# A change to a kernel

A Trainium2 kernel in Tile. Each change is traced through the code before it is run; then its result is given, and at the end why.

## The inputs

From the reference program:

~~~python
D_MODEL = 1024
BATCH = 1
SEQ = 1024
DEPTH = 1
DEC_BATCH = 8
DEC_SEQ = 4
PAST_LEN = 2048
PAGE_SIZE = 128
N_HEADS = 8
N_KV_HEADS = 2
HEAD_DIM = 64
GQA_GROUP = N_HEADS // N_KV_HEADS
ATTN_WIDTH = N_HEADS * HEAD_DIM
KV_WIDTH = N_KV_HEADS * HEAD_DIM
WINDOW = 128
CHUNK = 128
N_GATE_GROUPS = 4
GMLP_WIDTH = D_MODEL - ATTN_WIDTH
GROUP_CH = GMLP_WIDTH // N_GATE_GROUPS
PROJ_WIDTH = ATTN_WIDTH + 2 * KV_WIDTH + 2 * GMLP_WIDTH
D_FF = 2816
RMS_EPS = 1e-6
FFN_RESIDUAL = 0.5
kernel_name = "hymba_gmlp_swa_sink_macaron_step"
_first_inputs = setup_inputs
_narrow_inputs = setup_inputs
~~~

The reference program's inputs, by name, type and shape:

~~~text
x_prompt: float32 [1, 1024, 1024]
x_sample: float32 [8, 4, 1024]
cache_k: float32 [1, 8, 128, 2, 64]
cache_v: float32 [1, 8, 128, 2, 64]
ffn1_norm: float32 [1, 1024]
ffn1_w_gate: float32 [1, 1024, 2816]
ffn1_w_up: float32 [1, 1024, 2816]
ffn1_w_down: float32 [1, 2816, 1024]
mix_norm: float32 [1, 1024]
w_in: float32 [1, 1024, 1792]
attn_sinks: float32 [1, 8]
gmlp_v_norm: float32 [1, 4, 128]
gmlp_w_spatial: float32 [1, 4, 128, 128]
gmlp_b_spatial: float32 [1, 4, 128]
attn_out_norm: float32 [1, 512]
gmlp_out_norm: float32 [1, 512]
w_out: float32 [1, 1024, 1024]
ffn2_norm: float32 [1, 1024]
ffn2_w_gate: float32 [1, 1024, 2816]
ffn2_w_up: float32 [1, 1024, 2816]
ffn2_w_down: float32 [1, 2816, 1024]
final_norm: float32 [1024]
~~~

## The kernel

This version passes the check below. Parts that the changes do not touch are left out, as marked.

~~~python
from collections import deque
from contextlib import ExitStack
import numpy as np
import concourse.bass as bass
import concourse.tile as tile
from concourse import bacc, mybir
from concourse.bass_utils import run_bass_kernel_spmd
from concourse.masks import make_identity
F32 = mybir.dt.float32
F32R = mybir.dt.float32r
BF16 = mybir.dt.bfloat16
I32 = mybir.dt.int32
AF = mybir.ActivationFunctionType
ALU = mybir.AluOpType
AX = mybir.AxisListType
PSUM = bass.MemoryType.PSUM
D = 1024
NF = 22
NP = 11
NT = 1056
H = 528
PC = 264
T = [H, H]
T0 = [0, H]
HPIECES = [[(h, 0, PC), (h, PC, PC)] for h in range(2)]
DOUBLES = [list(range(p, min(p + 2, NP))) for p in range(0, NP, 2)]
NEG = 1.0e30
RATE = [0.5, 0.67, 0.7, 0.5]
ON_POOL = {0: (), 1: (), 2: (2, 5)}
STEPS = [(1, 5, 0, 2), (1, 0, 1, 1), (1, 2, 1, 1)]
LAT = {"rstd": 9.0, "gate": 14.7, "qk": 8.5, "pt": 2.5, "gelu": 7.2, "squares": 7.6, "sample": 12, "burst": 6.5, "keys": 9.6, "norm": 6.5, "factors": 10}
GELU_A = 0.044715 ** 0.5
GELU_C = 0.7978845608028654
def build(nc, tc, ctx, A):
    dbl = ctx.enter_context(tc.tile_pool(name="dbl", bufs=30))
    gp = ctx.enter_context(tc.tile_pool(name="g", bufs=4))
    wp = ctx.enter_context(tc.tile_pool(name="w", bufs=8))
    cp = ctx.enter_context(tc.tile_pool(name="c", bufs=1))
    tp = ctx.enter_context(tc.tile_pool(name="tmp", bufs=9))
    sp = ctx.enter_context(tc.tile_pool(name="small", bufs=4))
    dram = ctx.enter_context(tc.tile_pool(name="dram", bufs=1, space=bass.MemoryType.DRAM))
    psum = ctx.enter_context(ExitStack())
    def psum_pool(banks):
        nonlocal ps
        psum.close()
        ps = psum.enter_context(tc.tile_pool(name=f"ps{banks}", bufs=8 // banks, space=PSUM, reuse_waits="tile"))
    ps = None
    psum_pool(1)
    V, S, G, PE = nc.vector, nc.scalar, nc.gpsimd, nc.tensor
    load = nc.sync.dma_start
    def dtile(nm, shape=(128, 2, H), dt=F32):
        return dbl.tile(list(shape), dt, tag="d", name=nm)
    def gtile(nm, shape=(128, 2, H)):
        return gp.tile(list(shape), F32, tag="g", name=nm)
    def tmp(nm, dt=F32):
        return tp.tile([128, H], dt, tag="tmp", name=nm)
    def pst(nm):
        return ps.tile([128, 512], F32, tag="ps", name=nm)
    def pst2(nm):
        t = ps.tile([128, 2, 512], F32, tag="ps", name=nm)
        return t[:, :, :PC]
    def halves(x):
        return x.rearrange("p (j n) -> p j n", j=2)
    def small(nm, n=4, p=128):
        return sp.tile([p, n], F32, tag=f"s_{nm}", name=nm, bufs=1 if nm[0] == "s" else 2 if nm[0] == "g" else 3)
    class Quad:
        def __init__(self, nm, n, dt=F32, t=None):
            self.t = t or [dtile(f"{nm}{i}", dt=dt) for i in range(n // 2)]
        def __call__(self, k, o, n):
            return self.t[k // 2][:, k % 2, o:o + n]
    ones = cp.tile([128, 128], F32, name="ones")
    V.memset(ones, 1.0)
    ident = cp.tile([128, 128], F32, name="ident")
    make_identity(nc, ident[:])
    gains = cp.tile([128, 44], F32, name="gains")
    rst = cp.tile([128, NT], F32, name="rst")
    def raw_load(src, n=1024):
        raw = wp.tile([128, 1024], F32, tag="raw", name="raw", bufs=6)
        load(raw[:, :n], src)
        return raw
    def wtile(nm, shape=(128, 2, 512)):
        return wp.tile(list(shape), F32R, tag="w", name=nm)
    def wload(src, lo_on=None):
        raw = raw_load(src)
        hi, lo = wtile("whi", (128, 1024)), wtile("wlo", (128, 1024))
        S.copy(hi, raw)
        (lo_on or V).tensor_sub(lo, raw, hi.bitcast(F32))
        return hi, lo
    def wsplit(src):
        w = wtile("wb")
        S.copy(w[:, 0], src)
        V.tensor_sub(w[:, 1], src, w[:, 0].bitcast(F32))
        return w
    def mm3(p, n, w, xh, xl, ks, o, wcol=lambda k: k * 128):
        last = 3 * len(ks) - 1
        for i, k in enumerate(ks):
            for j, (a, b) in enumerate(((0, xh), (0, xl), (1, xh))):
                c = wcol(k)
                PE.matmul(p[:, :n], lhsT=w[a][:, c:c + 128], rhs=b(k, o, n), start=(3 * i + j == 0), stop=(3 * i + j == last))
    def tiny_rsqrt(a, n):
        b, c = small("gr", 5)[:, :n], small("gt", 5)[:, :n]
        V.tensor_scalar(c.bitcast(I32), a.bitcast(I32), 1, None, op0=ALU.arith_shift_right)
        V.tensor_scalar(b.bitcast(I32), c.bitcast(I32), -1, 0x5F3759DF, op0=ALU.mult, op1=ALU.add)
        for i in range(3):
            V.tensor_mul(c, b, b)
            V.scalar_tensor_tensor(c, c, -0.5, a, op0=ALU.mult, op1=ALU.mult)
            V.scalar_tensor_tensor(a if i == 2 else b, c, 1.5, b, op0=ALU.add, op1=ALU.mult)
    def rstd(acc, o, n, mul, eps, put):
        full, rest = n // 128, n % 128
# ... lines 110 to 129 left out
        yield 1.0, 1
    def squares(acc, x, o, n, first, add=None, on=None):
        s = acc[:, o:o + n] if first else tmp("sq")[:, :n]
        if on is None:
            S.activation(s, x, AF.Square)
        else:
            on.tensor_mul(s, x, x)
        if not first:
            (add or G).tensor_add(acc[:, o:o + n], acc[:, o:o + n], s)
    class Prep:
        def __init__(self, X, g0, plan):
            self.X, self.g0, self.plan = X, g0, plan
            self.hi, self.lo, self.acc = [None] * 2, [None] * 2, [None] * 2
            self.units, self.wait, self.gen, self.known = [0, 0], [[], []], [None] * 2, [False] * 2
        def split(self, h, k):
            n = T[h]
            if self.hi[h] is None:
                self.hi[h] = Quad(f"xh{h}", 8, F32R)
                self.lo[h] = Quad(f"xl{h}", 8, F32R)
            x, hi = self.X[h](k, 0, n), self.hi[h](k, 0, n)
            g = gains[:, self.g0 + k:self.g0 + k + 1]
            i = S.activation(hi, x, AF.Copy, scale=g)
            V.scalar_tensor_tensor(self.lo[h](k, 0, n), x, g, hi.bitcast(F32), op0=ALU.mult, op1=ALU.subtract)
            return i
        def square(self, h, k, add=None, on=None):
            first = self.acc[h] is None
            if first:
                self.acc[h] = tmp("acc")
            squares(self.acc[h], self.X[h](k, 0, T[h]), 0, T[h], first, add, on)
        def chunk(self, h, k):
            self.split(h, k)
            self.square(h, k)
        def evac(self, h, fn):
            self.units[h] += 1
            self.wait[h].append(fn)
            for hh in self.plan.get(sum(self.units), ()):
                if self.gen[hh] is None:
                    self.gen[hh] = self.factors(hh)
                next(self.gen[hh])
            for hh in range(2):
                if self.known[hh]:
                    for f in self.wait[hh]:
                        f()
                    self.wait[hh] = []
        def factors(self, h):
            def put(p, o):
                t = T0[h] + o
                S.copy(rst[:, t:t + p.shape[-1]], p)
            g = rstd(self.acc[h], 0, T[h], 1.0 / D, 1e-6, put)
            yield next(g)
            y = next(g)
            self.known[h] = True
            yield y
    def rs(h, o, n):
        return rst[:, T0[h] + o:T0[h] + o + n]
    class Blocks:
        def __init__(self, src, parts=None):
            self.w, self.src = {}, src
            if parts is None:
                self.r1, self.r2 = raw_load(src[:, :1024]), raw_load(src[:, 1024:])
            else:
                self.r1, self.r2 = (wp.tile([128, 1024], F32, tag="raw", name="raw", bufs=6) for _ in range(2))
                self.load(*parts)
        def load(self, *parts):
            for q in parts:
                load((self.r1, self.r2)[q // 2][:, q % 2 * 512:q % 2 * 512 + 512], self.src[:, q * 512:(q + 1) * 512])
        def plain(self, *which):
            for k in which:
                self.w[k] = wsplit({"22": self.r1[:, :512], "11": self.r1[:, 512:], "21": self.r2[:, :512], "12": self.r2[:, 512:]}[k])
            return self.w
        def first_sums(self):
            a11, a21 = self.r1[:, 512:], self.r2[:, :512]
            s13 = wp.tile([128, 1024], F32, tag="raw", name="s13", bufs=6)
            V.tensor_add(s13.rearrange("p (j n) -> p j n", j=2), self.r1.rearrange("p (j n) -> p j n", j=2), a21.unsqueeze(1).to_broadcast([128, 2, 512]))
            V.tensor_add(a21, s13[:, :512], a11)
            return s13, a21
        def sums(self):
            a22, a11, a21, a12 = self.r1[:, :512], self.r1[:, 512:], self.r2[:, :512], self.r2[:, 512:]
            self.w["a"] = wsplit(a11)
            s13, a21 = self.first_sums()
            self.w["s2"] = wsplit(a21)
            self.w["s1"] = wsplit(s13[:, :512])
            self.w["s3"] = wsplit(s13[:, 512:])
            self.w["12"] = wsplit(a12)
            self.w["22"] = wsplit(a22)
            s4 = tmp("s4")[:, :512]
            V.tensor_add(s4, a21, a12)
            self.w["s4"] = wsplit(s4)
            return self
    def operands(X, g0):
        b = {(i, j): [X[j].t[2 * i + kk] for kk in range(2)] for i in range(2) for j in range(2)}
        out = {}
        def norm(i, j):
            for kk in range(2):
                for c in range(2):
                    x, k = b[i, j][kk][:, c], 4 * i + 2 * kk + c
                    V.scalar_tensor_tensor(x, x, gains[:, g0 + k:g0 + k + 1], rs(j, 0, H), op0=ALU.mult, op1=ALU.mult)
        def split(nm, src):
            out[nm] = []
            for kk in range(2):
                hi, lo = dtile("th", dt=F32R), dtile("tl", dt=F32R)
                S.copy(hi, src[kk])
                V.tensor_sub(lo, src[kk], hi.bitcast(F32))
                out[nm].append((hi, lo))
        def each(f):
            for kk in range(2):
                f(kk)
        b11, b12, b21, b22 = b[0, 0], b[0, 1], b[1, 0], b[1, 1]
        norm(0, 0)
        split("a", b11)
        norm(0, 1)
        each(lambda kk: V.tensor_sub(b11[kk], b11[kk], b12[kk]))
        split("s1", b11)
        norm(1, 1)
        each(lambda kk: V.scalar_tensor_tensor(b11[kk], b11[kk], -1.0, b22[kk], op0=ALU.mult, op1=ALU.subtract))
        split("s2", b11)
        each(lambda kk: V.tensor_sub(b12[kk], b22[kk], b12[kk]))
        split("s3", b12)
        norm(1, 0)
        split("12", b21)
        each(lambda kk: V.scalar_tensor_tensor(b21[kk], b11[kk], -1.0, b21[kk], op0=ALU.mult, op1=ALU.subtract))
        split("22", b21)
        split("s4", b22)
        return out
    ORDER = ["a", "s2", "s3", "s1", "s4", "22", "12"]
    SUMS = [2, 4, 6, 7, 8, 10, 12, 14, 15, 16, 18]
    PLAIN = {"22": 0, "a": 512, "12": 1536}
    def ffn(X, P, wgu, wd, residual, first, done, tail):
        ht = {nm: dram.tile([128, NP, H], F32, name=f"ht_{nm}") for nm in ORDER}
        ws = {nm: dram.tile([128, NP, 512], F32, name=f"ws_{nm}") for nm in ("s1", "s2", "s3", "s4")}
        def put_away(p, ga, gb):
            b11, b12, b21, b22 = ga[:, 1], ga[:, 0], gb[:, 1], gb[:, 0]
            m1, m2, t4 = tmp("m1"), tmp("m2"), tmp("t4")
            V.tensor_sub(m1, b11, b12)
            V.tensor_add(m2, b22, m1)
            V.tensor_sub(t4, m2, b21)
            V.tensor_sub(b12, b22, b12)
            for nm, x in (("a", b11), ("s4", b22), ("12", b21), ("s1", m1), ("s2", m2), ("22", t4), ("s3", b12)):
                load(ht[nm][:, p, :], x)
        plan = deque((nm, q) for nm in ORDER for q in DOUBLES)
        loaded, have = deque(), deque()
        rest = deque((h, i) for j in (0, 2) for h in (1, 0) for i in (j, j + 1))
        def fetch(n):
            for nm, q in [plan.popleft() for _ in range(min(n, len(plan)))]:
                n, p0 = len(q), q[0]
                raw, t = wp.tile([128, 1024], F32, tag="raw", name="raw", bufs=6), dtile("ht")
                src = ws[nm][:, p0:p0 + n, :] if nm in ws else wd[p0:p0 + n, :, PLAIN[nm]:PLAIN[nm] + 512].rearrange("p k n -> k p n")
                tc.keep_in_program_order(load(t[:, :n], ht[nm][:, p0:p0 + n, :]))
                tc.keep_in_program_order(load(raw[:, :n * 512].rearrange("p (a n) -> p a n", a=n), src))
                loaded.append((n, raw, t))
        def split(n):
            for n, raw, t in [loaded.popleft() for _ in range(min(n, len(loaded)))]:
                th, tl = dtile("hh", dt=F32R), dtile("hl", dt=F32R)
                wh, wl = wtile("whi", (128, 1024)), wtile("wlo", (128, 1024))
                S.copy(wh[:, :n * 512], raw[:, :n * 512])
                V.tensor_sub(wl[:, :n * 512], raw[:, :n * 512], wh[:, :n * 512].bitcast(F32))
                S.copy(th[:, :n], t[:, :n])
                V.tensor_sub(tl[:, :n], t[:, :n], th[:, :n].bitcast(F32))
                have.append([((wh, th, i), (wh, tl, i), (wl, th, i)) for i in range(n)])
        def reload():
            if rest:
                h, i = rest.popleft()
                if type(X[h]) is Quad:
                    X[h] = [None] * 4
                X[h][i] = dtile(f"x{h}{i}")
                tc.keep_in_program_order(load(X[h][i], residual(i, h)))
        def sum_down(p):
            b = Blocks(wd[p])
            s13, s2 = b.first_sums()
            s4 = b.r1[:, :512]
            V.tensor_add(s4, s2, b.r2[:, 512:])
            for nm, x in (("s1", s13[:, :512]), ("s3", s13[:, 512:]), ("s2", s2), ("s4", s4)):
                load(ws[nm][:, p, :], x)
        ga, gb = gtile("ga"), gtile("gb")
        raws = [dtile(f"raw_up{i}") for i in range(2)]
        def products(w, h):
            tiles = [(row, j, pst("pg")) for row in range(2) for j in range(2)]
            for k in range(8):
                for row, j, p in tiles:
                    wk, c = w[f"{row + 1}{k // 4 + 1}"], k % 4 * 128
                    for i, (a, b) in enumerate(((0, P.hi), (0, P.lo), (1, P.hi))):
                        PE.matmul(p[:, :PC], lhsT=wk[:, a, c:c + 128], rhs=b[h](k, j * PC, PC), start=(k == 0 and i == 0), stop=(k == 7 and i == 2))
            return [((ga, gb)[row][:, h, j * PC:(j + 1) * PC], raws[row][:, h, j * PC:(j + 1) * PC], j * PC, p[:, :PC]) for row, j, p in tiles]
        def gate(w, h):
            for a, _, o, p in products(w, h):
                src = p
                if not P.known[h]:
                    S.copy(a, p)
                    src = a
                def evac(o=o, a=a, src=src):
                    r = rs(h, o, PC)
                    V.tensor_mul(a, src, r)
                    S.activation(a, a, AF.Silu)
                    V.tensor_mul(a, a, r)
                P.evac(h, evac)
        def up(w, h):
            for a, raw, o, p in products(w, h):
                src = p
                if not P.known[h]:
                    src = raw
                    S.copy(src, p)
                P.evac(h, lambda a=a, src=src: V.tensor_mul(a, src, a))
        for h in range(2):
            gate(first[0], h)
            up(first[1], h)
        pair0 = ga, gb
        psum_pool(2)
        B = operands(X, P.g0)
        units = [(p, m) for p in range(1, NP) for m in range(2)]
        W, st = {}, {}
        def prepare(n):
            if n < len(units):
                W[n] = Blocks(wgu[units[n]]).sums().w
        def mm(ps_, n, nm, start):
            w, b = W[n][nm], B[nm]
            for j in range(2):
                for kk in range(4):
                    for i, (a, c) in enumerate(((0, 0), (0, 1), (1, 0))):
                        PE.matmul(ps_[:, j], lhsT=w[:, a, kk * 128:(kk + 1) * 128], rhs=b[kk // 2][c][:, kk % 2, j * PC:(j + 1) * PC],
                                  start=(start and kk == 0 and i == 0), stop=(kk == 3 and i == 2), skip_group_check=True)
        def keep(nm, p):
            t = tmp(nm)
            S.copy(halves(t), p)
            return t
        def begin(n):
            if n < len(units):
                st[n] = pst2("pa")
                mm(st[n], n, "a", True)
        G_ = {}
        prepare(0)
        begin(0)
        for n, (p, m) in enumerate(units):
            a = st.pop(n)
            s = keep("s", a)
            if m == 0:
                G_[p] = gtile("ga"), gtile("gb")
            ga, gb = G_[p]
            def out(dst, c, t, neg):
                if m == 0:
                    V.tensor_add(halves(dst), c, halves(t))
                    return
                x = tmp("x")
                V.tensor_add(halves(x), c, halves(t))
                if neg:
                    V.scalar_tensor_tensor(dst, x, -1.0, dst, op0=ALU.mult, op1=ALU.mult)
                else:
                    V.tensor_mul(dst, x, dst)
            mm(a, n, "s2", False)
            u = keep("u", a)
            c = pst2("pc")
            mm(c, n, "s1", True)
            mm(a, n, "s3", False)
            v = keep("v", a)
            prepare(n + 1)
            if n == len(units) - 1:
                fetch(2)
            if n == 1:
                put_away(0, *pair0)
            if n in SUMS:
                sum_down(SUMS.index(n))
            out(gb[:, 1], c, v, True)
            b = pst2("pb")
            mm(b, n, "12", True)
            out(ga[:, 0], b, s, False)
            begin(n + 1)
            if n == len(units) - 1:
                split(2)
            mm(a, n, "22", False)
            if m == 0:
                S.activation(halves(gb[:, 0]), a, AF.Silu, scale=-1.0)
                S.activation(gb[:, 1], gb[:, 1], AF.Silu, scale=-1.0)
            else:
                V.scalar_tensor_tensor(halves(gb[:, 0]), a, -1.0, halves(gb[:, 0]), op0=ALU.mult, op1=ALU.mult)
            mm(c, n, "s4", False)
            out(ga[:, 1], c, u, False)
            if m == 0:
                S.activation(ga, ga, AF.Silu)
            else:
                if n == len(units) - 1:
                    fetch(2)
                put_away(p, *G_.pop(p))
            W.pop(n)
        U = [dtile(f"u{i}") for i in range(2)]
        def evacuate(nm, d, p, j0, nj):
            def x(row, h):
                c = 4 * row + d
                return (X[h].t if type(X[h]) is Quad else X[h])[c // 2][:, c % 2, j0 * PC:(j0 + nj) * PC].rearrange("p (j n) -> p j n", j=nj)
            def add(row, col, src, by):
                V.scalar_tensor_tensor(x(row, 2 - col), src, by, x(row, 2 - col), op0=ALU.mult, op1=ALU.add)
                if (nm, row, col) in (("s1", 1, 2), ("s4", 0, 2), ("22", 1, 1), ("12", 0, 1)):
                    done(2 - col, j0, nj, 4 * row + d)
            p = p[:, :nj]
            u = halves(U[d // 2][:, d % 2])
            if nm == "a":
                S.copy(u, p)
                add(0, 1, p, 0.5)
            elif nm == "s2":
                V.tensor_sub(u, u, p)
                add(0, 2, u, 0.5)
            elif nm == "s3":
                V.tensor_add(u, u, p)
                add(1, 1, u, -0.5)
                add(1, 2, u, -0.5)
            elif nm == "s1":
                add(1, 2, p, -0.5)
                add(0, 2, p, 0.5)
            else:
                add(*{"s4": (0, 2, p, 0.5), "22": (1, 1, p, -0.5), "12": (0, 1, p, 0.5)}[nm])
        for nm in ORDER:
            late = tail and nm == ORDER[-1]
            if nm == "s1":
                X[:] = [Quad(f"x{h}", 8, t=X[h]) for h in range(2)]
            sizes = [1, 1, 4] if late else [1, 1, 1, 1, 2]
            for bi, size in enumerate(sizes):
                while (plan or loaded) and len(have) < size + 2 and len(have) < 4:
                    split(1)
                    fetch(1)
                    reload()
                ops = [o for _ in range(size) for o in have.popleft()]
                if bi == 0:
                    ps_ = [None] * 4
                end = bi == len(sizes) - 1
                if late and end:
                    tail()
                for j0, nj in ((0, 1), (1, 1)) if late and end else ((0, 2),):
                    for d in range(4):
                        if ps_[d] is None:
                            ps_[d] = pst2("pd")
                        for j in range(j0, j0 + nj):
                            for oi, o in enumerate(ops):
                                for i, (w, t, k) in enumerate(o):
                                    PE.matmul(ps_[d][:, j], lhsT=w[:, k * 512 + d * 128:k * 512 + (d + 1) * 128], rhs=t[:, k, j * PC:(j + 1) * PC],
                                              start=(bi == 0 and oi == 0 and i == 0), stop=(end and oi == len(ops) - 1 and i == 2))
                        if end:
                            evacuate(nm, d, ps_[d][:, j0:j0 + nj], j0, nj)
    def plain_weights(wgu):
        return [Blocks(wgu[0, i]).plain("11", "21", "12", "22") for i in range(2)]
    def pair(x, i, t, n):
        return x[2 * i:2 * i + 2, :, t:t + n].rearrange("k p n -> p k n")
    X = [Quad(f"x{h}", 8) for h in range(2)]
    P1 = Prep(X, 0, {8: [0], 10: [0], 12: [1], 14: [1]})
    def load_x(h, *ks):
        for k in ks:
            load(X[h](k, 0, H), A["x"][k, :, T0[h]:T0[h] + H])
    load(gains, A["gains"])
    load_x(0, 0)
    gb_ = Blocks(A["f1_gu"][0, 0], (1, 2))
    pw = pst("warm")
    for _ in range(10):
        PE.matmul(pw[:, :128], lhsT=ones, rhs=ones, start=True, stop=True)
    load_x(0, 1, 2, 3)
    gb_.load(0, 3)
    gb_.plain("11", "21")
    for k in range(4):
        P1.split(0, k)
    load_x(0, 4, 5, 6, 7)
    first = [gb_.plain("12", "22")]
    for k in range(4, 8):
        P1.split(0, k)
    first.append(Blocks(A["f1_gu"][0, 1]).plain("11", "21", "12", "22"))
    load_x(1, *range(8))
    for k in range(8):
        P1.square(0, k, V)
    for k in range(8):
        P1.split(1, k)
    for k in range(8):
        P1.square(1, k, V)
    def mixer_consts():
        dist = tmp("dist")[:, :256]
        load(dist, A["dist"])
        for h in range(8):
# ... lines 501 to 511 left out
    class Interleave:
        def __init__(self):
            self.pending, self.active, self.now, self.credit, self.width = deque(), [], 0.0, 0.0, 2
        def later(self, gen, wait=None):
            if wait is not None:
                self.active.append((self.now + wait, False, gen))
            else:
                self.pending.append(gen)
        def step(self, must=False):
            started = sum(a[1] for a in self.active)
            if self.pending and started < self.width:
                self.active.append((self.now, True, self.pending.popleft()))
            ready = [a for a in self.active if a[0] <= self.now] or (must and sorted(self.active, key=lambda a: a[0])[:1])
            if not ready:
                return False
            a = ready[0]
            self.active.remove(a)
            got = next(a[2], None)
            if got:
                self.now += got[0]
                self.credit -= got[0]
                self.active.append((self.now + got[1], a[1], a[2]))
            return True
        def __call__(self, cost, rate):
            self.now += cost
            self.credit = min(self.credit + rate * cost, LAT["burst"])
            while self.credit > 0 and self.step():
                pass
        def until(self, done):
            while not done() and (self.pending or self.active):
                self.step(must=True)
    I = Interleave()
    finished, have_v = {}, set()
    def count(h, which, of):
        finished[h, which] = finished.get((h, which), 0) + 1
        if finished[h, which] == of:
            finished[h, which] = True
            I.later(norm_out(h, which), wait=LAT["norm"])
    QT, UT, GNS = [None] * 2, [None] * 2, [None] * 2
    def gelu2(y, p, r, n):
        s = tmp("gs")
        V.tensor_mul(y, p, r)
        S.activation(s[:, :n], y, AF.Square, scale=GELU_A)
        V.scalar_tensor_tensor(s[:, :n], s[:, :n], 1.0, y, op0=ALU.add, op1=ALU.mult)
        S.activation(s[:, :n], s[:, :n], AF.Tanh, scale=GELU_C)
        V.scalar_tensor_tensor(y, s[:, :n], 1.0, y, op0=ALU.add, op1=ALU.mult)
    def proj(P, h, kind, i, w, rate):
# ... lines 559 to 563 left out
        for hh, o, n in HPIECES[h]:
            p = pst("pp")
            mm3(p, n, w, P.hi[h], P.lo[h], range(8), o)
            def evac(o=o, n=n, pp=p[:, :n]):
                r = rs(h, o, n)
                if kind == "k":
                    V.tensor_mul(KT[:, T0[h] + o:T0[h] + o + n], pp, r)
                elif kind == "v":
                    V.tensor_mul(y[:, o:o + n], pp, r)
                elif kind == "q":
                    V.scalar_tensor_tensor(QT[h](i, o, n), pp, 0.125, r, op0=ALU.mult, op1=ALU.mult)
                elif kind == "u":
                    gelu2(UT[h](i, o, n), pp, r, n)
                else:
                    gelu2(y[:, o:o + n], pp, r, n)
# ... lines 579 to 586 left out
    def new_keys(h):
        p = pst("pt")
        t = tmp("kt")
        if h == 1:
            PE.transpose(p[:, 0:128], KT[:, H + 384:H + 512], ident)
            S.copy(t[:, :128], p[:, :128])
            load(A["pk"], t[:, :128])
        PE.transpose(p[:16, 128:256], KT[:, T0[h] + 512:T0[h] + 528], ident)
        S.copy(t[:16, 128:256], p[:16, 128:256])
        load(A["skn"][16 * h:16 * h + 16], t[:16, 128:256])
        yield 0.2, 0
    def token_major(y):
        p, p2 = pst("pt"), pst("pt2")
        for j in range(4):
            PE.transpose(p[:, j * 128:(j + 1) * 128], y[:, j * 128:(j + 1) * 128], ident)
        PE.transpose(p2[:16, :128], y[:, 512:528], ident)
        return p, p2
    def values(h, y):
        p, p2 = token_major(y)
        S.copy(VT[:, 4 * h:4 * h + 4, :], p.rearrange("p (j c) -> p j c", j=4))
        S.copy(VS[:, h, :], p2[:16, :128])
        if h == 1:
            load(A["pv"], VT[:, 7, :])
        load(A["svn"][16 * h:16 * h + 16], VS[:, h, :])
        have_v.add(h)
        yield 0.5, 0
# ... lines 613 to 623 left out
        for i, (src, j, m, _) in enumerate(rows):
# ... lines 625 to 627 left out
        for i, (src, j, m, dst) in enumerate(rows):
# ... lines 629 to 639 left out
    def gate_mix(h, g, gn, np_, nj, bias, w, o):
        pm = pst("pm")
        for j in range(nj):
            PE.matmul(pm[:, j * np_:(j + 1) * np_], lhsT=gn[:, j, :], rhs=w[:, g, :], start=True, stop=True)
        n = nj * np_
        m = tmp("mix")
        mv = m[:, :n].rearrange("p (j i) -> p j i", j=nj)
        V.scalar_tensor_tensor(mv, pm[:, :n].rearrange("p (j i) -> p j i", j=nj), gains[:, 40 + g:41 + g], bias[:, g:g + 1, :].to_broadcast([128, nj, np_]), op0=ALU.mult, op1=ALU.add)
        u = UT[h](g, o, n)
        V.scalar_tensor_tensor(u, m[:, :n], 0.5, u, op0=ALU.mult, op1=ALU.mult)
    def attention(b, c):
# ... lines 651 to 658 left out
        Pt = gtile("P", (128, 4, 256))
        mx, nm, sm = small("mx"), small("nm"), small("den")
# ... lines 661 to 682 left out
        PT = gtile("PT", (128, 2, 512))
# ... lines 684 to 716 left out
        V.tensor_reduce(mc, Sx, axis=AX.X, op=ALU.max)
        V.tensor_scalar(mc, mc, sinks_s, -1.0, op0=ALU.max, op1=ALU.mult)
        S.activation(Sx, Sx, AF.Exp, bias=mc, accum_out=sm)
        S.activation(es, mc, AF.Exp, bias=sinks_s)
# ... lines 721 to 746 left out
    orst, held = [[None, None], [None, None]], []
    def raw_out(h, which):
        return (QT[h], 16) if which == 0 else (UT[h], 20)
    def norm_out(h, which):
        src, _ = raw_out(h, which)
        n = T[h]
        acc, r = tmp("oacc"), tmp("orst")
        orst[h][which] = r
        for k in range(4):
            squares(acc, src(k, 0, n), 0, n, k == 0)
        yield 0.0, LAT["squares"]
        yield from rstd(acc, 0, n, 1.0 / 512, 1e-6, lambda p, o: S.copy(r[:, o:o + p.shape[-1]], p))
        done.add((h, which))
    def split_out(h, which):
        I.until(lambda: finished.get((h, which)) is True)
        src, g0 = raw_out(h, which)
        n = T[h]
        hi, lo = Quad(f"ah{which}", 4, F32R), Quad(f"al{which}", 4, F32R)
        parts[h][which] = hi, lo
        for k in range(4):
            x, g = src(k, 0, n), gains[:, g0 + k:g0 + k + 1]
            S.activation(hi(k, 0, n), x, AF.Copy, scale=g)
            V.scalar_tensor_tensor(lo(k, 0, n), x, g, hi(k, 0, n).bitcast(F32), op0=ALU.mult, op1=ALU.subtract)
    def out_proj(h, which, i, w, prep, rate):
        hi, lo = parts[h][which]
        for d in (2 * i, 2 * i + 1):
            for hh, o, n in HPIECES[h]:
                p = pst("pw")
                mm3(p, n, w, hi, lo, range(4), o, lambda k: (4 * (d % 2) + k) * 128)
                def evac(d=d, o=o, n=n, p=p):
                    t = tmp("wo")
                    V.tensor_mul(t[:, :n], p[:, :n], orst[h][which][:, o:o + n])
                    x = X[h](d, o, n)
                    G.tensor_add(x, x, t[:, :n])
                    if which == 0 and (h, o, n) == HPIECES[h][-1]:
                        prep(h, d)
                held.append(evac)
                I(n * 12 / 2400, rate)
                if len(held) > 4:
                    I.until(lambda: (h, which) in done)
                if (h, which) in done:
                    while held:
                        held.pop(0)()
    Pm, P2 = Prep(X, 8, {2: [0], 4: [0], 8: [1], 12: [1]}), Prep(X, 24, {8: [1], 11: [1]})
    def to_mixer(h, j0, nj, d):
        if h == 0:
            Pm.chunk(h, d)
        else:
            Pm.split(h, d)
    ffn(X, P1, A["f1_gu"], A["f1_d"], lambda i, h: pair(A["x"], i, T0[h], H), first, to_mixer, None)
    alibi = wp.tile([128, 8, 256], BF16, tag="w", name="alibi")
    psum_pool(1)
    sinks = cp.tile([128, 8], F32, name="sinks")
    gate_c = wp.tile([128, 2, 4, 128], F32, tag="w", name="gate_c")
    bsp, wt = gate_c[:, 0], gate_c[:, 1]
    bss = cp.tile([128, 4, 16], F32, name="bss")
    wts = cp.tile([16, 4, 16], F32, name="wts")
    sinks_s = cp.tile([128, 1], F32, name="sinks_s")
    KT = dtile("KT", (128, NT))
    VT = dtile("VT", (128, 8, 128))
    VS = cp.tile([16, 2, 128], F32, name="VS")
    kinds = [("k", 0), ("v", 0)] + [(t, i) for t in "qug" for i in range(4)]
    jobs = [("p", h, kind, i) for h in range(2) for kind, i in kinds] + [("o", h, which, i) for h in range(2) for which in (1, 0) for i in range(4)]
    spill = dram.tile([8, 128, NT], F32, name="spill")
    def final(h, d):
        P2.split(h, d)
        P2.square(h, d, V if h else G)
        load(spill[d, :, T0[h]:T0[h] + H], X[h](d, 0, H))
    def weight(t, h, kind, i):
        return wload(A["w_in"][{"k": 0, "v": 1, "q": 2, "u": 6, "g": 10}[kind] + i] if t == "p" else A["w_out"][kind, i], lo_on=G if t == "p" and i else None)
    w = weight(*jobs[0])
    wnext = weight(*jobs[1])
    for k in range(8):
        Pm.square(1, k)
    for job, ahead in zip(jobs, jobs[1:] + [None]):
        if job != jobs[0]:
# ... lines 823 to 826 left out
        I.width = 1 if t == "p" and h == 0 else 2
# ... lines 828 to 840 left out
        if (t, h, kind, i) == ("o", 0, 0, 3):
            I.later(P2.factors(0), wait=LAT["factors"])
        w = wnext
    I.until(lambda: P2.known[0])
    first = plain_weights(A["f2_gu"])
# ... lines 846 to 848 left out
    def last(h, j0, nj, d):
        if (h, d, j0, nj) in STEPS:
            next(ends[0])
        for piece, (hh, j, m) in enumerate(pieces):
            if hh == h and j0 <= j < j0 + nj:
                one(piece, h, j * PC, m * PC, d)
    def tail():
        next(ends[0])
        ends.pop()
    def one(piece, h, o, n, d):
        first = piece not in fin
# ... lines 860 to 864 left out
        def put(p, o2):
            m = p.shape[-1]
            r = tmp("fr")
            S.copy(r[:, :m], p)
            for k in range(8):
                x, g = X[h](k, o + o2, m), gains[:, 32 + k:33 + k]
                if k in ON_POOL[piece]:
                    S.activation(x, x, AF.Copy, scale=g)
                    G.tensor_mul(x, x, r[:, :m])
                else:
                    V.scalar_tensor_tensor(x, x, g, p if piece == 2 else r[:, :m], op0=ALU.mult, op1=ALU.mult)
                if k % 2:
                    load(pair(A["y"], k // 2, T0[h] + o + o2, m), X[h].t[k // 2][:, :, o + o2:o + o2 + m])
# ... lines 878 to 881 left out
    for _ in ends[0]:
        pass
def _heads():
    return np.concatenate([np.arange(64) + 64 * (4 * c + g) for g in range(4) for c in range(2)])
def _ktile(w):
    n = w.shape[1] // 128
    return w.reshape(8, 128, n, 128).transpose(2, 1, 0, 3).reshape(n, 128, 1024)
def _blocks(w):
    b = w.reshape(2, 4, 128, 2, NP, 128).transpose(4, 3, 0, 2, 1, 5).reshape(NP, 2, 2, 128, 512)
    return np.concatenate([b[:, 1, 1], b[:, 0, 0], b[:, 1, 0], b[:, 0, 1]], axis=2)
def _down(w):
    b = w.reshape(2, NP, 128, 2, 512).transpose(1, 3, 0, 2, 4)
    return np.concatenate([b[:, 1, 1], b[:, 0, 0], b[:, 1, 0], b[:, 0, 1]], axis=2)
def _tokens():
    return np.concatenate([np.arange(512), 1024 + np.arange(16), 512 + np.arange(512), 1040 + np.arange(16)])
def _cols(*vs):
    return np.concatenate([v.reshape(-1, 128).T for v in vs], axis=1)
def layout(i):
# ... lines 900 to 913 left out
    a["sinks"] = np.tile(i["attn_sinks"][0][None], (128, 1))
    a["sinks_s"] = np.tile(np.repeat(i["attn_sinks"][0], 4), 4)[:, None]
    a["vn"] = np.tile(i["gmlp_v_norm"][0][None], (16, 1, 1))
    a["bsp"] = np.tile(i["gmlp_b_spatial"][0][None], (128, 1, 1))
    a["bss"] = np.tile(i["gmlp_b_spatial"][0][None, :, :4], (128, 1, 4))
    wt = i["gmlp_w_spatial"][0].transpose(2, 0, 1)
    a["wt"] = wt
    a["wts"] = np.tile(wt[:4, :, :4], (4, 1, 4))
# ... lines 922 to 928 left out
    row = np.arange(128)
# ... lines 930 to 936 left out
OUTS = {"y": (8, 128, NT), "pk": (128, 128), "pv": (128, 128), "skc": (8, 124, 128), "svc": (8, 124, 128),
        "skn": (32, 128), "svn": (32, 128), "scv": (32, 4, 128)}
def program(shapes):
    nc = bacc.Bacc("TRN2", target_bir_lowering=False, num_devices=1, dynamic_dma_scratch_size=1024)
    aps = {k: nc.dram_tensor(k, s, F32, kind="ExternalInput").ap() for k, s in shapes.items()}
    aps.update({k: nc.dram_tensor(k, s, F32, kind="ExternalOutput").ap() for k, s in OUTS.items()})
    with tile.TileContext(nc) as tc, ExitStack() as ctx:
        build(nc, tc, ctx, aps)
    return nc
def kernel(**inputs):
    arrays = layout(inputs)
    nc = program({k: v.shape for k, v in arrays.items()})
    r = run_bass_kernel_spmd(nc, [arrays], core_ids=[0]).results[0]
    y = np.empty((NT, D), np.float32)
    y[_tokens()] = r["y"].reshape(D, NT).T
    kv = [np.concatenate([r[f"s{c}c"], r[f"s{c}n"].reshape(8, 4, 128)], axis=1).reshape(1, 8, 128, 2, 64) for c in "kv"]
    return (y[:1024].reshape(1, 1024, D), y[1024:].reshape(8, 4, D),
            r["pk"].reshape(1, 1, 128, 2, 64), r["pv"].reshape(1, 1, 128, 2, 64),
            kv[0], kv[1], r["scv"].reshape(1, 8, 4, 512))
~~~

## The check

Each version is built for the chip and then run in the instruction-level simulator with its race detector on. The run must end, and the outputs must be finite and agree with the reference within bounds. A version can fail by a data race, a semaphore race, a deadlock, NaN or inf, wrong values, a read of memory that it has not written, or a refusal by the build. The simulator fills memory that was never written with NaN and refuses most reads of bytes that still belong to an earlier tile. Tile gives a tile its slot at its first write; tiles of one tag take their slots in the order in which the code first writes them, while other ready work may be reordered; a deadlock over slots is found when the kernel is built.

## Change 1, to the kernel above

~~~diff
--- before.py
+++ after.py
@@ -26,8 +26,8 @@
 DOUBLES = [list(range(p, min(p + 2, NP))) for p in range(0, NP, 2)]
 NEG = 1.0e30
 RATE = [0.5, 0.67, 0.7, 0.5]
-ON_POOL = {0: (), 1: (), 2: (2, 5)}
-STEPS = [(1, 5, 0, 2), (1, 0, 1, 1), (1, 2, 1, 1)]
+ON_POOL = {0: (), 1: (), 2: (1, 4, 6)}
+STEPS = [(1, 5, 0, 2), (1, 0, 1, 1), (1, 1, 1, 1)]
 LAT = {"rstd": 9.0, "gate": 14.7, "qk": 8.5, "pt": 2.5, "gelu": 7.2, "squares": 7.6, "sample": 12, "burst": 6.5, "keys": 9.6, "norm": 6.5, "factors": 10}
 GELU_A = 0.044715 ** 0.5
 GELU_C = 0.7978845608028654
@@ -163,14 +163,16 @@
             self.units[h] += 1
             self.wait[h].append(fn)
             for hh in self.plan.get(sum(self.units), ()):
-                if self.gen[hh] is None:
-                    self.gen[hh] = self.factors(hh)
-                next(self.gen[hh])
+                self.step(hh)
             for hh in range(2):
                 if self.known[hh]:
                     for f in self.wait[hh]:
                         f()
                     self.wait[hh] = []
+        def step(self, h):
+            if self.gen[h] is None:
+                self.gen[h] = self.factors(h)
+            next(self.gen[h])
         def factors(self, h):
             def put(p, o):
                 t = T0[h] + o
@@ -184,7 +186,7 @@
         return rst[:, T0[h] + o:T0[h] + o + n]
     class Blocks:
         def __init__(self, src, parts=None):
-            self.w, self.src = {}, src
+            self.w, self.src, self.s13 = {}, src, None
             if parts is None:
                 self.r1, self.r2 = raw_load(src[:, :1024]), raw_load(src[:, 1024:])
             else:
@@ -200,22 +202,23 @@
         def first_sums(self):
             a11, a21 = self.r1[:, 512:], self.r2[:, :512]
             s13 = wp.tile([128, 1024], F32, tag="raw", name="s13", bufs=6)
-            V.tensor_add(s13.rearrange("p (j n) -> p j n", j=2), self.r1.rearrange("p (j n) -> p j n", j=2), a21.unsqueeze(1).to_broadcast([128, 2, 512]))
+            self.made = V.tensor_add(s13.rearrange("p (j n) -> p j n", j=2), self.r1.rearrange("p (j n) -> p j n", j=2), a21.unsqueeze(1).to_broadcast([128, 2, 512]))
             V.tensor_add(a21, s13[:, :512], a11)
             return s13, a21
-        def sums(self):
-            a22, a11, a21, a12 = self.r1[:, :512], self.r1[:, 512:], self.r2[:, :512], self.r2[:, 512:]
-            self.w["a"] = wsplit(a11)
-            s13, a21 = self.first_sums()
-            self.w["s2"] = wsplit(a21)
-            self.w["s1"] = wsplit(s13[:, :512])
-            self.w["s3"] = wsplit(s13[:, 512:])
-            self.w["12"] = wsplit(a12)
-            self.w["22"] = wsplit(a22)
-            s4 = tmp("s4")[:, :512]
-            V.tensor_add(s4, a21, a12)
-            self.w["s4"] = wsplit(s4)
-            return self
+        def __getitem__(self, nm):
+            if nm not in self.w:
+                if nm in ("s1", "s2", "s3") and self.s13 is None:
+                    self.s13, self.s2 = self.first_sums()
+                if nm == "s4":
+                    src = tmp("s4")[:, :512]
+                    V.tensor_add(src, self.s2, self.r2[:, 512:])
+                elif nm[0] == "s":
+                    src = {"s1": self.s13, "s2": self.s2, "s3": self.s13}[nm]
+                    src = src if nm == "s2" else src[:, :512] if nm == "s1" else src[:, 512:]
+                else:
+                    src = {"22": self.r1[:, :512], "a": self.r1[:, 512:], "12": self.r2[:, 512:]}[nm]
+                self.w[nm] = wsplit(src)
+            return self.w[nm]
     def operands(X, g0):
         b = {(i, j): [X[j].t[2 * i + kk] for kk in range(2)] for i in range(2) for j in range(2)}
         out = {}
@@ -235,24 +238,25 @@
             for kk in range(2):
                 f(kk)
         b11, b12, b21, b22 = b[0, 0], b[0, 1], b[1, 0], b[1, 1]
-        norm(0, 0)
-        split("a", b11)
-        norm(0, 1)
-        each(lambda kk: V.tensor_sub(b11[kk], b11[kk], b12[kk]))
-        split("s1", b11)
-        norm(1, 1)
-        each(lambda kk: V.scalar_tensor_tensor(b11[kk], b11[kk], -1.0, b22[kk], op0=ALU.mult, op1=ALU.subtract))
-        split("s2", b11)
-        each(lambda kk: V.tensor_sub(b12[kk], b22[kk], b12[kk]))
-        split("s3", b12)
-        norm(1, 0)
-        split("12", b21)
-        each(lambda kk: V.scalar_tensor_tensor(b21[kk], b11[kk], -1.0, b21[kk], op0=ALU.mult, op1=ALU.subtract))
-        split("22", b21)
-        split("s4", b22)
-        return out
+        def build(nm):
+            if nm == "a":
+                norm(0, 0)
+            elif nm == "s1":
+                norm(0, 1)
+                each(lambda kk: V.tensor_sub(b11[kk], b11[kk], b12[kk]))
+            elif nm == "s2":
+                norm(1, 1)
+                each(lambda kk: V.scalar_tensor_tensor(b11[kk], b11[kk], -1.0, b22[kk], op0=ALU.mult, op1=ALU.subtract))
+            elif nm == "s3":
+                each(lambda kk: V.tensor_sub(b12[kk], b22[kk], b12[kk]))
+            elif nm == "12":
+                norm(1, 0)
+            elif nm == "22":
+                each(lambda kk: V.scalar_tensor_tensor(b21[kk], b11[kk], -1.0, b21[kk], op0=ALU.mult, op1=ALU.subtract))
+            split(nm, {"a": b11, "s1": b11, "s2": b11, "s3": b12, "s4": b22, "12": b21, "22": b21}[nm])
+        return out, build
     ORDER = ["a", "s2", "s3", "s1", "s4", "22", "12"]
-    SUMS = [2, 4, 6, 7, 8, 10, 12, 14, 15, 16, 18]
+    SUMS = [3, 4, 6, 7, 8, 10, 12, 14, 15, 16, 18]
     PLAIN = {"22": 0, "a": 512, "12": 1536}
     def ffn(X, P, wgu, wd, residual, first, done, tail):
         ht = {nm: dram.tile([128, NP, H], F32, name=f"ht_{nm}") for nm in ORDER}
@@ -280,7 +284,10 @@
         def split(n):
             for n, raw, t in [loaded.popleft() for _ in range(min(n, len(loaded)))]:
                 th, tl = dtile("hh", dt=F32R), dtile("hl", dt=F32R)
-                wh, wl = wtile("whi", (128, 1024)), wtile("wlo", (128, 1024))
+                if tail and not plan and len(loaded) < 2:
+                    wh, wl = (gp.tile([128, 1024], F32R, tag="g", name=x) for x in ("whg", "wlg"))
+                else:
+                    wh, wl = wtile("whi", (128, 1024)), wtile("wlo", (128, 1024))
                 S.copy(wh[:, :n * 512], raw[:, :n * 512])
                 V.tensor_sub(wl[:, :n * 512], raw[:, :n * 512], wh[:, :n * 512].bitcast(F32))
                 S.copy(th[:, :n], t[:, :n])
@@ -302,44 +309,38 @@
                 load(ws[nm][:, p, :], x)
         ga, gb = gtile("ga"), gtile("gb")
         raws = [dtile(f"raw_up{i}") for i in range(2)]
-        def products(w, h):
+        def products(stage, w, h):
             tiles = [(row, j, pst("pg")) for row in range(2) for j in range(2)]
             for k in range(8):
+                if (stage, k) in P.plan:
+                    P.step(P.plan[stage, k])
                 for row, j, p in tiles:
                     wk, c = w[f"{row + 1}{k // 4 + 1}"], k % 4 * 128
                     for i, (a, b) in enumerate(((0, P.hi), (0, P.lo), (1, P.hi))):
                         PE.matmul(p[:, :PC], lhsT=wk[:, a, c:c + 128], rhs=b[h](k, j * PC, PC), start=(k == 0 and i == 0), stop=(k == 7 and i == 2))
-            return [((ga, gb)[row][:, h, j * PC:(j + 1) * PC], raws[row][:, h, j * PC:(j + 1) * PC], j * PC, p[:, :PC]) for row, j, p in tiles]
-        def gate(w, h):
-            for a, _, o, p in products(w, h):
-                src = p
-                if not P.known[h]:
-                    S.copy(a, p)
-                    src = a
-                def evac(o=o, a=a, src=src):
-                    r = rs(h, o, PC)
-                    V.tensor_mul(a, src, r)
-                    S.activation(a, a, AF.Silu)
-                    V.tensor_mul(a, a, r)
-                P.evac(h, evac)
-        def up(w, h):
-            for a, raw, o, p in products(w, h):
-                src = p
-                if not P.known[h]:
-                    src = raw
-                    S.copy(src, p)
-                P.evac(h, lambda a=a, src=src: V.tensor_mul(a, src, a))
+            for row, j, p in tiles:
+                S.copy(((ga, gb) if stage % 2 == 0 else raws)[row][:, h, j * PC:(j + 1) * PC], p[:, :PC])
         for h in range(2):
-            gate(first[0], h)
-            up(first[1], h)
-        pair0 = ga, gb
+            for i in range(2):
+                products(2 * h + i, first[i], h)
         psum_pool(2)
-        B = operands(X, P.g0)
+        def finish_pair0():
+            r = rst.rearrange("p (h n) -> p h n", h=2)
+            for g, u in zip((ga, gb), raws):
+                V.tensor_mul(g, g, r)
+                S.activation(g, g, AF.Silu)
+                V.tensor_mul(g, g, r)
+                V.tensor_mul(g, g, u)
+            return ga, gb
+        B, build = operands(X, P.g0)
         units = [(p, m) for p in range(1, NP) for m in range(2)]
         W, st = {}, {}
         def prepare(n):
             if n < len(units):
-                W[n] = Blocks(wgu[units[n]]).sums().w
+                if n not in W:
+                    W[n] = Blocks(wgu[units[n]])
+                for nm in ("a", "s2", "s1", "s3", "12", "22", "s4"):
+                    W[n][nm]
         def mm(ps_, n, nm, start):
             w, b = W[n][nm], B[nm]
             for j in range(2):
@@ -355,10 +356,59 @@
             if n < len(units):
                 st[n] = pst2("pa")
                 mm(st[n], n, "a", True)
-        G_ = {}
-        prepare(0)
-        begin(0)
-        for n, (p, m) in enumerate(units):
+        G_ = {1: (gtile("ga"), gtile("gb"))}
+        def first_two():
+            ga, gb = G_[1]
+            for n in range(2):
+                W[n] = Blocks(wgu[units[n]])
+            a, c, b, t = [None] * 2, [None] * 2, [None] * 2, {}
+            def both(nm, ps_, start):
+                build(nm)
+                for n in range(2):
+                    if start:
+                        ps_[n] = pst2("pa")
+                    mm(ps_[n], n, nm, start)
+            def save(nm, dst):
+                S.copy(halves(dst), a[0])
+                t[nm] = keep(nm, a[1])
+            def result(ps_, dst, nm, neg=False):
+                V.tensor_add(halves(dst), ps_[0], halves(dst))
+                S.activation(dst, dst, AF.Silu, scale=-1.0 if neg else 1.0)
+                x = tmp("x")
+                V.tensor_add(halves(x), ps_[1], halves(t[nm]))
+                if neg:
+                    V.scalar_tensor_tensor(dst, x, -1.0, dst, op0=ALU.mult, op1=ALU.mult)
+                else:
+                    V.tensor_mul(dst, x, dst)
+            both("a", a, True)
+            save("s", ga[:, 0])
+            build("s1")
+            both("s2", a, False)
+            save("u", ga[:, 1])
+            for n in range(2):
+                c[n] = pst2("pc")
+                mm(c[n], n, "s1", True)
+            both("s3", a, False)
+            save("v", gb[:, 1])
+            result(c, gb[:, 1], "v", True)
+            both("s4", c, False)
+            result(c, ga[:, 1], "u")
+            pair0 = finish_pair0()
+            with tc.issue_after(W[1].made.ins):
+                W[2] = Blocks(wgu[units[2]])
+            prepare(2)
+            both("12", b, True)
+            result(b, ga[:, 0], "s")
+            build("22")
+            begin(2)
+            for n in range(2):
+                mm(a[n], n, "22", False)
+            S.activation(halves(gb[:, 0]), a[0], AF.Silu, scale=-1.0)
+            V.scalar_tensor_tensor(halves(gb[:, 0]), a[1], -1.0, halves(gb[:, 0]), op0=ALU.mult, op1=ALU.mult)
+            put_away(0, *pair0)
+            put_away(1, *G_.pop(1))
+        first_two()
+        for n, (p, m) in list(enumerate(units))[2:]:
             a = st.pop(n)
             s = keep("s", a)
             if m == 0:
@@ -383,8 +433,6 @@
             prepare(n + 1)
             if n == len(units) - 1:
                 fetch(2)
-            if n == 1:
-                put_away(0, *pair0)
             if n in SUMS:
                 sum_down(SUMS.index(n))
             out(gb[:, 1], c, v, True)
@@ -407,6 +455,8 @@
             else:
                 if n == len(units) - 1:
                     fetch(2)
+                    reload()
+                    reload()
                 put_away(p, *G_.pop(p))
             W.pop(n)
         U = [dtile(f"u{i}") for i in range(2)]
@@ -439,9 +489,9 @@
             late = tail and nm == ORDER[-1]
             if nm == "s1":
                 X[:] = [Quad(f"x{h}", 8, t=X[h]) for h in range(2)]
-            sizes = [1, 1, 4] if late else [1, 1, 1, 1, 2]
+            sizes = [6] if late else [1, 1, 1, 1, 2]
             for bi, size in enumerate(sizes):
-                while (plan or loaded) and len(have) < size + 2 and len(have) < 4:
+                while (plan or loaded) and len(have) < max(size, min(size + 2, 4)):
                     split(1)
                     fetch(1)
                     reload()
@@ -467,7 +517,7 @@
     def pair(x, i, t, n):
         return x[2 * i:2 * i + 2, :, t:t + n].rearrange("k p n -> p k n")
     X = [Quad(f"x{h}", 8) for h in range(2)]
-    P1 = Prep(X, 0, {8: [0], 10: [0], 12: [1], 14: [1]})
+    P1 = Prep(X, 0, {(1, 2): 0, (2, 0): 0, (2, 4): 1, (3, 0): 1})
     def load_x(h, *ks):
         for k in ks:
             load(X[h](k, 0, H), A["x"][k, :, T0[h]:T0[h] + H])
@@ -787,7 +837,7 @@
                 if (h, which) in done:
                     while held:
                         held.pop(0)()
-    Pm, P2 = Prep(X, 8, {2: [0], 4: [0], 8: [1], 12: [1]}), Prep(X, 24, {8: [1], 11: [1]})
+    Pm, P2 = Prep(X, 8, {2: [0], 4: [0], 8: [1], 12: [1]}), Prep(X, 24, {(1, 7): 1, (2, 3): 1})
     def to_mixer(h, j0, nj, d):
         if h == 0:
             Pm.chunk(h, d)
~~~

### Trace

1. The hunks, in order.
- `ON_POOL`, `STEPS`: chunks 1, 4, 6 of piece 2 go to ScalarE and GpSimd; the third `next(ends[0])` moves to d=1.
- `Prep.step`: the generator advance is factored out.
- `Blocks`: `sums` becomes a lazy `__getitem__`; tags "w" (8 slots), "raw" (6), "tmp" (9).
- `operands`: becomes `build(nm)`; tag "d" (30 slots).
- `SUMS`: first entry 2 becomes 3.
- `split`: late weights `whg`, `wlg` in tag "g" (4 slots).
- `products`, `finish_pair0`: raw copies to `ga`, `gb`, `raws`; scaling by `rst` later.
- `first_two`: units 0 and 1 run together; PSUM "ps" (4 slots of 2 banks), "raw", "w", "g"; `W[2]` is loaded under `issue_after`.
- Main loop starts at n=2; `put_away(0)` moves; two extra `reload()`.
- `sizes` `[6]` for the late pass, new `while` bound.
- New plans for `P1`, `P2`.

2. Is `rst` written before its new readers? `factors` yields twice and sets `known` on the second step. `P1` steps half 0 at (1,2) and (2,0), half 1 at (2,4) and (3,0): two steps each, all inside `products`, before `build("a")` and `finish_pair0`. `P2` has half 0 from `I.until(lambda: P2.known[0])` and half 1 at (1,7), (2,3). The view `rst.rearrange(..., h=2)` is [128,2,528], matching `ga[:, h]`. The body of `rstd` is left out. On the printed lines both halves are complete in time.

3. Order inside `build`. `first_two` calls a, s1, s2, s3, s4, 12, 22. "s3" reads b12 (normed at s1) and b22 (normed at s2). "s4" splits b22, which is not overwritten after its norm at s2. "22" reads b11 (the s2 value) and b21 after `split("12")`. The operands equal the old ones. In `__getitem__`, "s4" reads `self.s2`, set when "s2" was first requested; `both("s2")` precedes `both("s4")`, so the name exists.

4. PSUM slots in `first_two`. a[0], a[1], c[0], c[1] fill 4 of 4. `result(c, ga[:, 1], "u")` is the last reader of c, so b[0], b[1] take those slots. `result(b, ...)` frees b, and `begin(2)` takes one. Accumulation continues on a and c after the mid-group reads by `save` and `result`; each tile owns its banks, and the Trainium skill, PSUM — Partial Sum Buffer, allows a synchronised read of a partial sum mid-group. The count never passes 4.

5. Tag "w" up to `prepare(2)`. The eight plain weights are all dead after `products(3, ...)`. The tiles a, s2, s1, s3, s4 of `W[0]` and `W[1]` each die at their `mm`. `prepare(2)` then writes seven tiles in the order a, s2, s1, s3, 12, 22, s4. `both("12", b, True)` follows, so `W[0]["12"]` is the eighth and `W[1]["12"]` reuses its slot. The count fits, but it fixes an order: `W[2]["s2"]` is first written before `W[0]["12"]`, `W[1]["12"]`, `W[0]["22"]` and `W[1]["22"]`.

6. Tag "raw", `bufs=6`, by hand.
- `W[n] = Blocks(...)` for n=0,1: r1₀, r2₀, r1₁, r2₁ (4 slots).
- `both("s2")` triggers `first_sums` twice: s13₀, s13₁ (6 slots).
- s13₀ and s13₁ are read last by `wsplit` for "s3" in `both("s3")`; two slots come free.
- `W[2] = Blocks(wgu[units[2]])`: r1₂, r2₂ take them (6 slots).
- `prepare(2)`: `W[2]["a"]` reads r1₂; `W[2]["s2"]` calls `first_sums`, which asks for s13₂, a seventh tile.

Which of the six can be released? The last readers are:
- r2₀, r2₁: `"12": self.r2[:, 512:]`, in `wsplit` for `W[0]["12"]`, `W[1]["12"]`.
- r1₀, r1₁: `"22": self.r1[:, :512]`, in `wsplit` for `W[0]["22"]`, `W[1]["22"]`.
- r1₂, r2₂: the add that writes s13₂ reads both.

7. Can reordering break the wait? Each of the four readers of units 0 and 1 starts with `S.copy(w[:, 0], src)`, the first write of a "w" tile that step 5 placed after `W[2]["s2"]`. That tile's source is `a21`, written by `V.tensor_add(a21, s13[:, :512], a11)`, which reads s13₂. The chain is: s13₂ needs a raw slot; a slot needs `W[0]["12"]` or one of the three later tiles written; those follow `W[2]["s2"]` in tag order; `W[2]["s2"]` needs s13₂. A free eighth "w" slot does not help, since tiles of one tag are first written in code order. `tc.issue_after(W[1].made.ins)` only adds an ordering edge and frees nothing. In the old code `sums` finished all seven splits of a block before the next block's were requested, so no "w" tile that released a raw tile stood behind one that waited for it. The cycle is closed, and it arises in the first `ffn` call.

8. Main loop, n=2 to 19. `prepare(n + 1)` behaves as the old `sums`; at n=19 it does nothing. `sum_down(0)` at n=3 writes `ws[nm][:, 0]` long before `fetch` at n=19; `SUMS` keeps 11 distinct entries for p=0..10. `put_away(0)` and `put_away(1)` both run once, in `first_two`.

9. ga, gb of pair 0 and `G_[1]` fill 4 of 4; `G_[2]` at n=2 waits for two of the four to be released by the `put_away` calls, which do not depend on it. In the late pass six doubles are held together: 12 weight tiles. The list comprehension pops first, so `len(loaded) < 2` holds at each split, and `not plan` is true for the last two doubles only. That gives 4 "g" tiles and 8 "w" tiles, each at its limit and neither over. A [128,1024] F32R tile is 4096 bytes, under the 4224 of the tag.

10. The `while` bound: size 1 gives 3, size 2 gives 4, as before; size 6 gives 6. With `sizes = [6]`, bi=0 is both start and end, so `start` falls on oi=0, i=0 for every (d, j) bank.

11. Extra `reload()` at n=19: `rest` yields (1,0), (1,1), new tiles loaded from the residual, which `evacuate("a")` reads as `x(0, 1)`. `B` holds its own split tiles, so replacing `X[1]` disturbs nothing. All eight are loaded well before "s1".

12. `ON_POOL`: GpSimd reads `x` and `r`, both SBUF, so no PSUM operand reaches it; k=1 is scaled before the store under `if k % 2`. The effect of the `STEPS` move rests on lines of `one` that are left out.

13. Weighing. Steps 2 to 4 and 8 to 11 close; step 12 stays partly open but lies at the end of the run. Steps 6 and 7 give a slot cycle between tags "raw" and "w" that holds on every schedule and is met while the kernel is built, before any value is computed. The forecast is a deadlock over slots at `prepare(2)` in `first_two`.

Verdict before the run: it deadlocks (chance of passing: 7 in 100).

### Result

The version deadlocked.

~~~text
DeadlockException: Deadlock detected!
Tile gss_9200 (needed by I-9202, InstMemset from kernel.py::673) is waiting for a slot of tag 's_gss' of pool 'small' (bufs=2); all of that tag's slots are held by gss_8964, gss_9057.
Tile gv_9731 (needed by I-9732, InstMemset from kernel.py::117) is waiting for a slot of tag 's_gv' of pool 'small' (bufs=2); all of that tag's slots are held by gv_8064, gv_8298.
Tile s13_1136 (needed by I-1137, InstTensorTensor from kernel.py::205) is waiting for a slot of tag 'raw' of pool 'w' (bufs=6); all of that tag's slots are held by raw_1129, raw_1131, raw_752, raw_754, raw_756, raw_758.
If the tiles on a line above must be live at the same time, raise bufs= for their tag or give some of them another tag.
  line 998, in kernel: nc = program({k: v.shape for k, v in arrays.items()})
  line 993, in program: with tile.TileContext(nc) as tc, ExitStack() as ctx:
~~~

## Trying a fix

Steps 6 and 7 found this fault: s13_1136 is the seventh raw tile, asked for at line 205 under `prepare(2)`; raw_752 to raw_758 are the four of units 0 and 1, raw_1129 and raw_1131 those of `W[2]`. The "12" splits must come before `prepare(2)`.

~~~diff
--- before.py
+++ after.py
@@ -397,6 +397,6 @@
             with tc.issue_after(W[1].made.ins):
                 W[2] = Blocks(wgu[units[2]])
+            both("12", b, True)
             prepare(2)
-            both("12", b, True)
             result(b, ga[:, 0], "s")
             build("22")
~~~

The two "12" splits release r2 of units 0 and 1, so s13 of unit 2 finds a raw slot. Tag "w" then holds seven tiles of `W[2]` plus one "22"; the other waits for `W[2]["a"]`, freed by `begin(2)`, which needs only b's PSUM. Tag "d" peaks at exactly 30 in `build("22")`. The gss and gv lines look like work queued behind. The left-out tail code, entered earlier by `sizes = [6]`, remains the main risk. Chance of passing: 77 in 100.

The patched version passed the check.

The pass confirms that the cycle is gone and that the gss and gv waits were not separate faults. "must come before" is too strong: splitting either unit's "22" first would also release a raw tile. The count of 30 for tag "d" keeps both `b21` tiles live to the end of `split("22")`; in code order the first has its last read before the second pair of split tiles is written, so the count there is 29. The patch cures the fault and keeps the early load of `W[2]`, but gives up splitting unit 2 ahead of the "12" products. The tail risk rested on left-out lines. The patched version was not run on a chip.

## Why change 1 failed

The rule that decides comes from the check's description of Tile: tiles of one tag are first written in code order, so a read that releases a slot in one tag can be held back by its own output's place in another.

On a chip. The build stops while the instructions are being ordered, so no program exists and nothing reaches a chip.

The trace in hindsight. Steps 6 and 7 decided it, and step 5 supplied the "w" order that closes the cycle. Step 6 lists the add that writes s13₂ among the last readers of r1₂ and r2₂, but unit 2's "22" and "12" splits read them later; the two tiles are held either way. The placement in the first `ffn` call is likely, since I-1137 is far earlier than I-9202, but the message does not name the call.

Step 2 rested on the left-out `rstd`, and step 12 on the left-out `one`. The failing build stopped before the simulator could run either. The patched version keeps those edits and the late-pass counts of step 9, so its pass bears them out together, in the build and the simulator only; it tests none of them alone. The trace named no second fault, and the run showed none.

To carry over. When a Tile change defers or interleaves the reads that release a staging tile, count the live tiles of that tag at each new first write. For a full tag, check that at least one reader that would release a slot does not write a tile ordered, in another tag, behind a tile that needs the one that waits.
